# A change to a kernel

A Trainium2 kernel in raw Bass. Each change is traced through the code before it is run; then its result is given, and at the end why.

## The inputs

From the reference program:

~~~python
D_MODEL = 1024
BATCH = 1
SEQ = 512
DEPTH = 2
DEC_BATCH = 8
DEC_SEQ = 8
PAST_LEN = 2048
PAGE_SIZE = 128
N_HEADS = 16
HEAD_DIM = D_MODEL // N_HEADS
KV_HEADS = 2
GROUP = N_HEADS // KV_HEADS
IDX_HEADS = 8
IDX_DIM = 64
TOPK_MAX = 256
WINDOW = 128
N_BUCKETS = 32
MAX_DISTANCE = 128
D_FF = 2688
RMS_EPS = 1e-6
Q_BLOCK = 128
N_A_LAYERS = (DEPTH + 1) // 2
N_B_LAYERS = DEPTH // 2
QW = N_HEADS * HEAD_DIM
KVW = KV_HEADS * HEAD_DIM
A_SPLITS = (QW, QW + KVW, QW + 2 * KVW, QW + 2 * KVW + IDX_HEADS * IDX_DIM,
            QW + 2 * KVW + IDX_HEADS * IDX_DIM + IDX_DIM)
A_IN = A_SPLITS[-1] + IDX_HEADS
B_SPLITS = (QW, QW + KVW)
B_IN = QW + 2 * KVW
NEG = float(np.finfo(np.float32).min)
kernel_name = 'hybrid_dsa_swa_macaron_step'
_drawn_inputs = setup_inputs
def setup_inputs(seed: int = 0) -> dict:
    key = jax.random.key(seed)
    ks = jax.random.split(key, 18)
    n_pages = PAST_LEN // PAGE_SIZE
    n_pool = (5 * DEC_BATCH * n_pages) // 4
    def nrm(k, shape, scale=1.0):
        return jax.random.normal(k, shape, jnp.float32) * scale
    page_table = jax.random.permutation(ks[5], n_pool)[:DEC_BATCH * n_pages].reshape(DEC_BATCH, n_pages).astype(jnp.int32)
    return {
        'x_prompt': nrm(ks[0], (BATCH, SEQ, D_MODEL)),
        'x_sample': nrm(ks[1], (DEC_BATCH, DEC_SEQ, D_MODEL)),
        'cache_kv': nrm(ks[2], (N_A_LAYERS, n_pool, PAGE_SIZE, 2, KV_HEADS, HEAD_DIM)),
        'cache_idx': nrm(ks[3], (N_A_LAYERS, n_pool, PAGE_SIZE, IDX_DIM)),
        'state_win_kv': nrm(ks[4], (N_B_LAYERS, DEC_BATCH, WINDOW, 2, KV_HEADS, HEAD_DIM)),
        'page_table': page_table,
        'rel_bias': nrm(ks[6], (N_BUCKETS, N_HEADS), 0.5),
        'ffn_norm': 1.0 + nrm(ks[7], (DEPTH, 2, D_MODEL), 0.1),
        'ffn_w_gate': nrm(ks[8], (DEPTH, 2, D_MODEL, D_FF), D_MODEL ** -0.5),
        'ffn_w_up': nrm(ks[9], (DEPTH, 2, D_MODEL, D_FF), D_MODEL ** -0.5),
        'ffn_w_down': nrm(ks[10], (DEPTH, 2, D_FF, D_MODEL), D_FF ** -0.5),
        'mix_norm': 1.0 + nrm(ks[11], (DEPTH, D_MODEL), 0.1),
        'a_w_in': nrm(ks[12], (N_A_LAYERS, D_MODEL, A_IN), D_MODEL ** -0.5),
        'a_w_out': nrm(ks[13], (N_A_LAYERS, QW, D_MODEL), QW ** -0.5),
        'b_w_in': nrm(ks[14], (N_B_LAYERS, D_MODEL, B_IN), D_MODEL ** -0.5),
        'b_w_out': nrm(ks[15], (N_B_LAYERS, QW, D_MODEL), QW ** -0.5),
        'b_sinks': nrm(ks[16], (N_B_LAYERS, N_HEADS)),
        'final_norm': 1.0 + nrm(ks[17], (D_MODEL,), 0.1),
    }
def setup_inputs(seed=0):
    import zlib
    import numpy as np
    out = dict(_drawn_inputs(seed))
    spreads = {}
    factors = {'b_sinks': 5.248}
    for name, (base, spread) in spreads.items():
        noise = np.random.default_rng([zlib.crc32(name.encode()), seed]).standard_normal(out[name].shape)
        drawn = base * np.exp(spread * noise) if base else spread * noise
        out[name] = jnp.asarray(drawn.astype(out[name].dtype))
    for name, factor in factors.items():
        out[name] = (out[name] * factor).astype(out[name].dtype)
    return out
~~~

## The kernel

This version passes the check below. Parts that the changes do not touch are left out, as marked.

~~~python
import math
from contextlib import ExitStack
import concourse.bass as bass
import numpy as np
from concourse import mybir
F32 = mybir.dt.float32
F32R = mybir.dt.float32r
BF16 = mybir.dt.bfloat16
ALU = mybir.AluOpType
ACT = mybir.ActivationFunctionType
AX = mybir.AxisListType.X
P = 128
D = 1024
ND = D // P
SEQ = 512
NQT = SEQ // P
NB, NT = 8, 8
NS = NB * NT
TOK = SEQ + NS
HALF = TOK // 2
NTT = -(-TOK // P)
FF = 2688
NF = FF // P
HEADS, HD, KVH = 16, 64, 2
GRP = HEADS // KVH
IH, IDIM = 8, 64
PAST, PAGE = 2048, 128
NPG = PAST // PAGE
NPOOL = 5 * NB * NPG // 4
KEYS = PAST + NT
NEAR = P + NT
TOPK_P = min(256, SEQ // 4)
TOPK_S = min(256, KEYS // 4)
QW, KVW = HEADS * HD, KVH * HD
A_IN = QW + 2 * KVW + IH * IDIM + IDIM + IH
EPS = 1e-6
MASK = -1.0e30
TAKEN = -3.0e38
NBUCK, MAXD = 32, 128
GW = 3 * P
SKEW = HEADS * GW
RING = 3
DB = NF // RING
GU_CHUNKS, DN_CHUNKS = 2 * NF, ND * RING
A_CHUNKS, B_CHUNKS = 1 + IH // 2 + 2 + GRP, 2 + GRP
def layout():
    at, chunk, acc, event = {}, 0, 0, 1
    for name, chunks, accs, events in (
            ("ffn0", GU_CHUNKS + DN_CHUNKS, GU_CHUNKS, 1), ("inA", A_CHUNKS, A_CHUNKS, 0), ("outA", ND, 0, 1),
            ("ffn1", GU_CHUNKS + DN_CHUNKS, GU_CHUNKS, 1), ("ffn2", GU_CHUNKS + DN_CHUNKS, GU_CHUNKS, 1),
            ("inB", B_CHUNKS, B_CHUNKS, 0), ("outB", ND, 0, 1), ("ffn3", GU_CHUNKS + DN_CHUNKS, GU_CHUNKS, 1)):
        at[name] = (chunk, acc, event)
        chunk, acc, event = chunk + chunks, acc + accs, event + events
    return at
class Steps:
    def __init__(self, eng, sem):
        self.eng, self.sem, self.n, self.i, self.per = eng, sem, 0, None, 0
    def mark(self, ins):
        ins.then_inc(self.sem, 1)
        self.n += 1
    def settle(self):
        self.eng.wait_ge(self.sem, self.n if self.i is None else self.i * self.per + self.n)
    def done(self, ins):
        self.mark(ins)
        self.settle()
    def loop(self, i, per):
        self.i, self.per, self.first = i, per, self.n
    def end(self, times):
        assert self.n == self.first + self.per
        self.n, self.i = self.first + self.per * times, None
def mixer_memory(sb, L):
    m = {}
    def mb(c, name, shape, dt=F32):
        m[name] = sb(c, name + L, shape, dt)
    with ExitStack() as c:
        mb(c, "kT", [P, TOK])
# ... lines 77 to 114 left out
                with ExitStack() as c3:
                    mb(c3, "vT", [P, TOK])
                    mb(c3, "kiT", [P, TOK])
                    mb(c3, "qiT", [P, IH // 2, TOK])
                    mb(c3, "qiS", [P, NB, IH, NT])
                    mb(c3, "r", [P, 2, SEQ])
                    mb(c3, "kiw", [P, NTT, IDIM + IH])
                    mb(c3, "wis", [P, NQT, IH])
                    mb(c3, "wbl", [P, NB // 2, NS])
                    mb(c3, "pairm", [P, NB // 2, NS])
                    mb(c3, "cmask", [P, P])
                    mb(c3, "rep", [P, P])
                    mb(c3, "tailm", [NS, NT])
            with ExitStack() as c2:
                mb(c2, "KT", [P, 2, PAST])
                mb(c2, "ps", [P, KEYS])
                mb(c2, "pts", [P, NPG + 1, P])
                mb(c2, "os", [P, P])
        else:
            mb(c, "kv", [P, NB, 2 * KVW])
            mb(c, "qbd", [P, NB, P])
            mb(c, "wm", [P, P])
            mb(c, "wmS", [P, NEAR])
            mb(c, "qT", [P, GRP, TOK])
            mb(c, "strip", [P, KVH, GRP, 2 * P])
            mb(c, "vT", [P, TOK])
            mb(c, "p", [P, 2, KVH, SEQ])
            mb(c, "pt", [P, KVH, NQT, P])
            mb(c, "otok", [P, GRP, KVH, HD])
            mb(c, "KT", [P, 2, P])
            mb(c, "ps", [P, NEAR])
            mb(c, "pts", [P, 2, P])
            mb(c, "os", [P, P])
    return m
def bass_hybrid_step(nc, io):
    at = layout()
    ctx = ExitStack()
    with ctx:
        def sb(c, name, shape, dt=F32):
            return c.enter_context(nc.sbuf_tensor(name, shape, dt))
        def sem(name):
            return ctx.enter_context(nc.semaphore(name))
        X = sb(ctx, "X", [P, ND, TOK])
        XH = sb(ctx, "XH", [P, ND, TOK], F32R)
        XL = sb(ctx, "XL", [P, ND, TOK], F32R)
        WST = [sb(ctx, f"WST{s}", [P, ND * P]) for s in range(RING)]
        WSP = [sb(ctx, f"WSP{s}", [P, 2, ND * P], F32R) for s in range(RING)]
        rstd = sb(ctx, "rstd", [P, TOK])
        ssum = sb(ctx, "ssum", [P, TOK])
        sq = sb(ctx, "sq", [P, TOK])
        ident = sb(ctx, "ident", [P, P])
        identb = sb(ctx, "identb", [P, P], BF16)
        ones = sb(ctx, "ones", [P, P])
        gains = sb(ctx, "gains", [P, 7 * ND])
        warm = sb(ctx, "warm", [P, 3])
        with ExitStack() as c:
            GH = sb(c, "GH", [P, NF, TOK], F32R)
            GL = sb(c, "GL", [P, NF, TOK], F32R)
            gs = sb(c, "gs", [P, 2, TOK])
            us = sb(c, "us", [P, TOK])
        with ExitStack() as c:
            xtok = sb(c, "xtok", [P, NTT, D])
            grows = sb(c, "grows", [7 * ND, P])
            tabx = sb(c, "tabx", [NBUCK + 1, HEADS])
            coef = sb(c, "coef", [NBUCK + 1, GW])
            gvec = sb(c, "gvec", [HEADS, GW])
        mixers = {L: mixer_memory(sb, L) for L in "AB"}
        psum = ctx.enter_context(nc.psum_tensor("psum", [P, 8, SEQ], F32))
        bank = [psum[:, k, :] for k in range(8)]
        PS = [psum[:, 2 * k:2 * k + 2, :] for k in range(4)]
        sample_logits = psum[:, 0:5, :].rearrange("p k c -> p (k c)")
        gscr = nc.dram_tensor("gscr", [P * (SKEW + 1)], F32, kind="Internal")
        stage_in = [sem(f"stage_in{s}") for s in range(RING)]
        w_hi, w_split, w_used = sem("w_hi"), sem("w_split"), sem("w_used")
        acc_evac = sem("acc_evac")
        silu_done, gh_ready = sem("silu_done"), sem("gh_ready")
        x_upd, sq_done, ssum_done = sem("x_upd"), sem("sq_done"), sem("ssum_done")
        xh_done, xl_done = sem("xh_done"), sem("xl_done")
        stat_done, var_done, sd_done, rstd_done = sem("stat_done"), sem("var_done"), sem("sd_done"), sem("rstd_done")
        const_in, x_in, ones_set, xt_done = sem("const_in"), sem("x_in"), sem("ones_set"), sem("xt_done")
        gain_ps, gain_set, g_ps, g_set, g_out = (sem("gain_ps"), sem("gain_set"), sem("g_ps"), sem("g_set"),
                                                 sem("g_out"))
        identb_in = sem("identb_in")
        fin_x, fin_ps, fin_sb = sem("fin_x"), sem("fin_ps"), sem("fin_sb")
        kiw_out, kv_out, y_out = sem("kiw_out"), sem("kv_out"), sem("y_out")
        carried = sem("carried")
        dve_step, act_step = sem("dve_step"), sem("act_step")
        MS = {L: {k: sem(k + L) for k in (
            "mix_in", "strip_in", "kiw_ps", "kiw_sb", "rep_ps", "wbl_set", "qis_set", "kist_in0", "kist_in1",
            "kict_ps", "kic_set", "dots_ps", "r_set", "r_usedS", "r_usedP", "s_evac", "kvt_ps", "kvt_sb",
            "vnew_ps", "vnew_sb", "qbd_set", "pmask_set", "maskS_set", "selb_in", "strip_set", "qk_ps", "nm_set", "p_set", "pt_ps",
            "pt_evac", "pv_ps", "es_in", "es_set", "o_evac", "ot_ps", "ot_evac", "kv_in0", "kv_in1", "ktS_ps",
            "ktS_evac", "qkS_ps", "nmS_set", "psS_set", "ptS_ps", "ptS_evac", "pvS_ps", "esS_in", "esS_set",
            "osS_set", "otS_ps", "otS_evac", "cm_used")} for L in "AB"}
        def used(n):
            return n + 1 + RING
        def over(name):
            n = dict(ffn=GU_CHUNKS + DN_CHUNKS, inA=A_CHUNKS, inB=B_CHUNKS, out=ND)
            return used(at[name][0] + n[name if name in n else name[:3]] - 1)
        def gh_base(name):
            return NF * int(name[3])
        norm_of = {0: 0, 1: 4, 2: 1, 3: 2, 4: 5, 5: 3}
        STAT = PS[3]
        def halves(ap):
            return ap.rearrange("p (h t) -> p h t", h=2)
        def gain(n, d):
            return gains[:, n * ND + d:n * ND + d + 1]
        def acc(k):
            return PS[k % RING][:, :, 0:HALF]
        block = ctx.enter_context(nc.Block())
        @block.sync
        def _(sp):
            def chunk(n, i, per, parts):
                s = n % RING
                sp.wait_ge(w_split, n + 1 + per * i)
                for dst, src in parts(WST[s]):
                    sp.dma_start(dst, src).then_inc(stage_in[s], 16)
            def cols(w, c0, width=P):
                v = w.rearrange("(b p) n -> p b n", p=P)
                def parts(st):
                    d = st[:, 0:ND * width].rearrange("p (b c) -> p b c", b=ND)
                    return [(d[h * 64:h * 64 + 64], v[h * 64:h * 64 + 64, :, bass.ds(c0, width)]) for h in range(2)]
                return parts
            def cols_of_group(w, g):
                v = w.rearrange("(b p) n -> p b n", p=P)
                def parts(st):
                    d = st[:, :].rearrange("p (b n c) -> p b n c", b=ND, n=KVH)
                    return [(d[:, :, n], v[:, :, (n * GRP + g) * HD:(n * GRP + g + 1) * HD]) for n in range(KVH)]
                return parts
            def ffn(name, l, s):
                n0 = at[name][0]
                wg, wu, wd = io["ffn_w_gate"][l, s], io["ffn_w_up"][l, s], io["ffn_w_down"][l, s]
                with sp.Fori(0, NF // RING) as i:
                    for j in range(2 * RING):
                        chunk(n0 + j, i, 2 * RING, cols((wg, wu)[j % 2], (i * RING + j // 2) * P))
                v = wd.rearrange("(q b p) n -> q p b n", q=RING, p=P)
                with sp.Fori(0, ND) as i:
                    for q in range(RING):
                        def parts(st):
                            d = st[:, 0:DB * P].rearrange("p (b c) -> p b c", b=DB)
                            return [(d[h * 64:h * 64 + 64], v[q, h * 64:h * 64 + 64, :, bass.ds(i * P, P)])
                                    for h in range(2)]
                        chunk(n0 + GU_CHUNKS + q, i, RING, parts)
            def project_out(name, w, first, last):
                n0 = at[name][0]
                v = w.rearrange("(n g d) m -> n d g m", n=KVH, d=HD)
                for t in range(first, last):
                    def parts(st):
                        d = st[:, :].rearrange("p (g c) -> p g c", g=GRP)
                        return [(d[n * HD:(n + 1) * HD], v[n, :, :, t * P:(t + 1) * P]) for n in range(KVH)]
                    chunk(n0 + t, 0, 0, parts)
            def kist(b):
                ms = MS["A"]
                if b < 2:
                    sp.wait_ge(w_used, over("ffn0"))
                else:
                    sp.wait_ge(ms["kict_ps"], 2 * (b - 1))
                with sp.Fori(0, NPG) as j:
                    page = sp.value_load(io["page_table"][b:b + 1, bass.ds(j, 1)], min_val=0, max_val=NPOOL - 1)
                    sp.dma_start(mixers["A"]["kist"][:, b % 2, bass.ds(j, 1), :],
                                 io["cache_idx"][0, bass.ds(page, 1)].rearrange("a k d -> k a d"))\
                      .then_inc(ms[f"kist_in{b % 2}"], 16)
            def kv_pages(b):
                ms = MS["A"]
                if b == 0:
                    sp.wait_ge(ms["pmask_set"], NQT - 1)
                elif b == 1:
                    sp.wait_ge(ms["ot_evac"], 2 * NQT)
                else:
                    sp.wait_ge(ms["pvS_ps"], b - 1)
                with sp.Fori(0, NPG) as j:
                    page = sp.value_load(io["page_table"][b:b + 1, bass.ds(j, 1)], min_val=0, max_val=NPOOL - 1)
                    sp.dma_start(mixers["A"][f"kv{b % 2}"][:, bass.ds(j, 1), :],
                                 io["cache_kv"][0, bass.ds(page, 1)].rearrange("a k s n d -> k a (s n d)"))\
                      .then_inc(ms[f"kv_in{b % 2}"], 16)
            ffn("ffn0", 0, 0)
            w = io["a_w_in"][0]
            n0 = at["inA"][0]
            o_qi = QW + 2 * KVW
            todo = [cols(w, o_qi + IH * IDIM, IDIM + IH)] + [cols(w, o_qi + c * P) for c in range(IH // 2)]
            todo += [cols(w, QW), cols(w, QW + KVW)] + [cols_of_group(w, g) for g in range(GRP)]
            for c, parts in enumerate(todo):
                chunk(n0 + c, 0, 0, parts)
                if 2 <= c < 6:
                    kist(2 * (c - 2))
                    kist(2 * (c - 2) + 1)
            project_out("outA", io["a_w_out"][0], 0, RING)
            for b in range(NB):
                kv_pages(b)
            project_out("outA", io["a_w_out"][0], RING, ND)
            ffn("ffn1", 0, 1)
            ffn("ffn2", 1, 0)
            w = io["b_w_in"][0]
            todo = [cols(w, QW), cols(w, QW + KVW)] + [cols_of_group(w, g) for g in range(GRP)]
            for c, parts in enumerate(todo):
                chunk(at["inB"][0] + c, 0, 0, parts)
            project_out("outB", io["b_w_out"][0], 0, ND)
            ffn("ffn3", 1, 1)
        @block.gpsimd
        def _(pool):
            pool.memset(warm[:, 0:1], 0.0).then_inc(w_split, RING)
            pool.memset(warm[:, 1:2], 0.0).then_inc(w_used, RING)
            pool.memset(warm[:, 2:3], 0.0).then_inc(acc_evac, RING)
            pool.dma_start(identb[:, :], io["c_ident"]).then_inc(identb_in, 16)
            def split(n, i, per, width):
                s = n % RING
                k = 0 if i is None else per * i
                pool.wait_ge(stage_in[s], 32 * (n // RING + 1) + (0 if i is None else 32 * (per // RING) * i))
                pool.wait_ge(w_used, n + 1 + k)
                if i is not None:
                    pool.sem_inc(carried, 1)
                nc.gpsimd.tensor_copy(WSP[s][:, 0, 0:width], WST[s][:, 0:width]).then_inc(w_hi, 1)
                pool.wait_ge(w_hi, n + 1 + k)
                nc.gpsimd.tensor_tensor(WSP[s][:, 1, 0:width], WST[s][:, 0:width],
                                        WSP[s][:, 0, 0:width].bitcast(F32), ALU.subtract).then_inc(w_split, 1)
            def ffn(name):
                n0 = at[name][0]
                with pool.Fori(0, NF // RING) as i:
                    for j in range(2 * RING):
                        split(n0 + j, i, 2 * RING, ND * P)
                with pool.Fori(0, ND) as i:
                    for q in range(RING):
                        split(n0 + GU_CHUNKS + q, i, RING, DB * P)
            ffn("ffn0")
            pool.wait_ge(w_used, over("ffn0"))
            pool.dma_start(mixers["A"]["selb"][:, :, :], io["c_selb"].rearrange("s (b r) -> s b r", b=NB))\
                .then_inc(MS["A"]["selb_in"], 16)
            for c in range(A_CHUNKS):
                split(at["inA"][0] + c, None, 0, ND * (IDIM + IH) if c == 0 else ND * P)
            for t in range(ND):
                split(at["outA"][0] + t, None, 0, ND * P)
            ffn("ffn1")
            ffn("ffn2")
            for c in range(B_CHUNKS):
                split(at["inB"][0] + c, None, 0, ND * P)
            for t in range(ND):
                split(at["outB"][0] + t, None, 0, ND * P)
            ffn("ffn3")
        @block.tensor
        def _(pe):
            mm = nc.tensor.matmul
            def mm3(out, slot, b, width, H, L, first, last):
                w = WSP[slot]
                for k, (part, x) in enumerate(((0, H), (0, L), (1, H))):
                    for h in range(2):
                        ins = mm(out[0:width, h, :], w[:, part, b * width:(b + 1) * width],
                                 x[:, h * HALF:(h + 1) * HALF], start=first and k == 0, stop=last and k == 2)
                return ins
            def statistics(e):
                pe.wait_ge(ssum_done, 8 * e + 8)
                for h in range(2):
                    ins = mm(STAT[:, h, 0:HALF], ones[:, :], ssum[:, h * HALF:(h + 1) * HALF], start=True, stop=True)
                ins.then_inc(stat_done, 1)
            def project(n, a, i, per, width):
                k = 0 if i is None else per * i
                pe.wait_ge(w_split, n + 1 + RING + k)
                pe.wait_ge(acc_evac, a + 1 + k)
                for b in range(ND):
                    ins = mm3(acc(a), n % RING, b, width, XH[:, b, :], XL[:, b, :], b == 0, b == ND - 1)
                ins.then_inc(w_used, 1)
            def ffn(name):
                n0, a0, e = at[name]
                pe.wait_ge(xl_done, 8 * e)
                statistics(e - 1)
                with pe.Fori(0, NF // RING) as i:
                    for j in range(2 * RING):
                        project(n0 + j, a0 + j, i, 2 * RING, P)
                aend = a0 + GU_CHUNKS
                pe.wait_ge(acc_evac, aend - 1 + RING)
                with pe.Fori(0, ND // 2) as i:
                    for j in range(2):
                        pe.wait_ge(x_upd, 8 * e + j - 1 + 2 * i)
                        for q in range(RING):
                            n = n0 + GU_CHUNKS + j * RING + q
                            pe.wait_ge(w_split, n + 1 + RING + 2 * RING * i)
                            pe.wait_ge(gh_ready, gh_base(name) + DB * (q + 1))
                            for b in range(DB):
                                ins = mm3(acc(aend + j), n % RING, b, P, GH[:, q * DB + b, :], GL[:, q * DB + b, :],
                                          q == 0 and b == 0, q == RING - 1 and b == DB - 1)
                            ins.then_inc(w_used, 1)
            def project_out(name, aend):
                n0, _, e = at[name]
                for t in range(ND):
                    n = n0 + t
                    if t > 1:
                        pe.wait_ge(x_upd, 8 * e + t - 1)
                    pe.wait_ge(w_split, n + 1 + RING)
                    for b in range(ND):
                        ins = mm3(acc(aend + t % 2), n % RING, b, P, XH[:, b, :], XL[:, b, :], b == 0, b == ND - 1)
                    ins.then_inc(w_used, 1)
# ... lines 405 to 476 left out
            def sample_attention(L, m, ms):
                npg, ktg, ptg, ring = sample_shape(L)
                LG = sample_logits
# ... lines 480 to 484 left out
                def bank_of(kind, b, k):
                    at_ = ring.index((kind, b, k))
                    if at_ > 1:
                        kind0, b0, k0 = ring[at_ - 2]
                        if kind0 == "kt":
                            pe.wait_ge(ms["ktS_evac"], b0 * len(ktg) + k0 + 1)
                        else:
                            pe.wait_ge(ms["ptS_evac"], b0 * len(ptg) + k0 + 1)
                    return bank[5 + at_ % 2]
                def keys(b):
                    if L == "A":
                        pe.wait_ge(ms[f"kv_in{b % 2}"], 16 * NPG * (b // 2 + 1))
                    else:
                        pe.wait_ge(ms["kv_in0"], 16)
                    for k, pages in enumerate(ktg):
                        bk = bank_of("kt", b, k)
                        for c, j in enumerate(pages):
                            src = m[f"kv{b % 2}"][:, j, 0:KVW] if L == "A" else m["kv"][:, b, 0:KVW]
                            ins = nc.tensor.transpose(bk[:, c * P:(c + 1) * P], src, ident[:, :])
                        ins.then_inc(ms["ktS_ps"], 1)
# ... lines 505 to 519 left out
                def weights_transposed(b):
                    pe.wait_ge(ms["psS_set"], b + 1)
                    for k, tiles in enumerate(ptg):
                        bk = bank_of("pt", b, k)
                        for c, j in enumerate(tiles):
                            w = P if j < npg else NT
                            ins = nc.tensor.transpose(bk[0:w, c * P:(c + 1) * P], m["ps"][:, j * P:j * P + w],
                                                      ident[:, :])
                        ins.then_inc(ms["ptS_ps"], 1)
                def values(b):
                    pe.wait_ge(ms["ptS_evac"], len(ptg) * (b + 1))
                    if b:
                        pe.wait_ge(ms["otS_evac"], b)
                    for j in range(npg):
                        v = m[f"kv{b % 2}"][:, j, KVW:2 * KVW] if L == "A" else m["kv"][:, b, KVW:2 * KVW]
                        mm(bank[7][:, 0:P], m["pts"][:, j, :], v, start=j == 0, stop=False)
                    mm(bank[7][:, 0:P], m["pts"][0:NT, npg, :], m["vnew"][:, b, :], start=False, stop=True)\
                        .then_inc(ms["pvS_ps"], 1)
# ... lines 538 to 573 left out
                def weigh(u, k, gr, j):
                    w = SEQ if gr else NT
                    pe.wait_ge(ms["r_set"], u + 1)
                    if j == 0 and k > 1:
                        pe.wait_ge(ms["s_evac"], k - 1)
                    ins = mm(bank[4 + k % 2][0:NS, 0:w], m["wbl"][:, j, :], m["r"][:, u % 2, 0:w],
                             start=j == 0, stop=j == NB // 2 - 1)
                    ins.then_inc(ms["r_usedS"], 1)
# ... lines 582 to 650 left out
            project_out("outA", aend)
            ffn("ffn1")
            ffn("ffn2")
            m, ms = mixers["B"], MS["B"]
# ... lines 655 to 666 left out
            project_out("outB", aend)
            ffn("ffn3")
            pe.wait_ge(x_upd, 8 * 7)
            statistics(6)
# ... lines 671 to 682 left out
        def _(act):
            fn = nc.scalar.activation
            steps = Steps(act, act_step)
            def update(e, deferred=False):
                def high(d):
                    fn(XH[:, d, :], X[:, d, :], ACT.Copy, scale=gain(norm_of[e], d)).then_inc(xh_done, 1)
                for d in range(ND):
                    act.wait_ge(x_upd, 8 * e + d + 1)
                    if e or d:
                        act.wait_ge(ssum_done, 8 * e + d)
                    fn(sq[:, :], X[:, d, :], ACT.Square).then_inc(sq_done, 1)
                    if e in norm_of and not deferred:
                        high(d)
                if deferred:
                    act.wait_ge(w_used, over({2: "outA", 5: "outB"}[e]))
                    for d in range(ND):
                        high(d)
            def root(e):
                act.wait_ge(var_done, e + 1)
                fn(rstd[:, :], rstd[:, :], ACT.Sqrt).then_inc(sd_done, 1)
            def ffn(name):
                n0, a0, e = at[name]
                root(e - 1)
                with act.Fori(0, NF // RING) as i:
                    for j in range(RING):
                        act.wait_ge(acc_evac, RING + a0 + 2 * j + 1 + 2 * RING * i)
                        fn(gs[:, j % 2, :], gs[:, j % 2, :], ACT.Silu).then_inc(silu_done, 1)
            def copy_rows(m, ms, L):
                for t in range(NTT):
                    w = min(P, TOK - t * P)
                    act.wait_ge(ms["kvt_ps"], t + 1)
                    fn(m["kvtok"][0:w, t, :], bank[6 + t % 2][0:w, 0:2 * KVW], ACT.Copy).then_inc(ms["kvt_sb"], 1)
                for h in range(2):
                    act.wait_ge(ms["vnew_ps"], h + 1)
                    fn(m["vnew"][:, 4 * h:4 * h + 4, :],
                       bank[6 + (NTT + h) % 2][0:NT, :].rearrange("t (b c) -> t b c", b=4), ACT.Copy)\
                        .then_inc(ms["vnew_sb"], 1)
                act.wait_ge(ms["kvt_sb"], NTT)
            def attention_loads(m, ms):
                act.wait_ge(g_out, 16)
                act.dma_start(m["strip"].rearrange("p n g x -> p (n g) x"),
                              bass.AP(tensor=gscr, offset=P - 1, ap=[[SKEW, P], [GW, HEADS], [1, 2 * P]]))\
                    .then_inc(ms["strip_in"], 16)
                for h in range(HEADS):
                    act.dma_start(m["biasS"][h * NT:(h + 1) * NT, :],
                                  bass.AP(tensor=gscr, offset=h * GW + P - 1, ap=[[SKEW, NT], [1, NEAR]]))\
                        .then_inc(ms["strip_in"], 16)
            def prompt_attention(L, m, ms):
                units = [(i, g) for i in range(NQT) for g in range(GRP)]
                def exps(u):
                    i, g = units[u]
                    nk = key_range(L, i)[1]
                    act.wait_ge(ms["nm_set"], u + 1)
                    if u > 1:
                        act.wait_ge(ms["pt_ps"], 2 * (u - 1))
                    for n in range(KVH):
                        fn(m["p"][:, u % 2, n, 0:nk], PS[u % 2][:, n, 0:nk], ACT.Exp,
                           bias=m["nm"][:, i, n, g:g + 1], accum_out=m["rs"][:, i, n, g:g + 1])\
                            .then_inc(ms["p_set"], 1)
# ... lines 742 to 747 left out
                        act.wait_ge(ms["pt_ps"], 2 * u + n + 1)
                        if u:
                            act.wait_ge(ms["pv_ps"], 2 * u - 1 + n)
                        fn(m["pt"][:, n, 0:nk // P, :].rearrange("p a b -> p (a b)"), bank[4 + n][:, 0:nk], ACT.Copy)\
                            .then_inc(ms["pt_evac"], 1)
                    if L == "B" and g == GRP - 1:
                        act.wait_ge(ms["es_in"], i + 1)
                        fn(m["es"][:, :, :], m["es"][:, :, :], ACT.Exp).then_inc(ms["es_set"], 1)
            def sample_attention(L, m, ms):
                npg, ktg, ptg, ring = sample_shape(L)
                def keys(b):
                    for k, pages in enumerate(ktg):
                        act.wait_ge(ms["ktS_ps"], b * len(ktg) + k + 1)
                        if b > 1:
                            act.wait_ge(ms["qkS_ps"], b - 1)
                        w = len(pages) * P
                        fn(m["KT"][:, b % 2, pages[0] * P:pages[0] * P + w],
                           bank[5 + ring.index(("kt", b, k)) % 2][:, 0:w], ACT.Copy).then_inc(ms["ktS_evac"], 1)
                keys(0)
                keys(1)
                for b in range(NB):
                    act.wait_ge(ms["nmS_set"], b + 1)
                    if b:
                        act.wait_ge(ms["ptS_ps"], len(ptg) * b)
                    fn(m["ps"][:, 0:npg * PAGE + NT], sample_logits[:, 0:npg * PAGE + NT], ACT.Exp,
                       bias=m["nmS"][:, b:b + 1], accum_out=m["rsS"][:, b:b + 1]).then_inc(ms["psS_set"], 1)
                    if L == "B":
                        fn(m["esS"][:, b:b + 1], m["nsinkS"][:, :], ACT.Exp, scale=-1.0,
                           bias=m["nmS"][:, b:b + 1]).then_inc(ms["esS_set"], 1)
                    if b + 2 < NB:
                        keys(b + 2)
            for dst, src in ((ident[:, :], io["c_ident"]), (grows[0:4 * ND, :], io["ffn_norm"].rearrange(
                    "l s (d p) -> (l s d) p", p=P)), (grows[4 * ND:6 * ND, :], io["mix_norm"].rearrange(
                    "l (d p) -> (l d) p", p=P)), (grows[6 * ND:7 * ND, :], io["final_norm"].rearrange(
                    "(d p) -> d p", p=P)), (tabx[0:NBUCK, :], io["rel_bias"]), (coef[:, :], io["c_coef"])):
                act.dma_start(dst, src).then_inc(const_in, 16)
            for t in range(NTT):
                src = io["x_prompt"][0, t * P:(t + 1) * P, :] if t < NQT else \
                    io["x_sample"].rearrange("b t d -> (b t) d")
                act.dma_start(xtok[0:src.shape[0], t, :], src).then_inc(x_in, 16)
            act.wait_ge(gain_ps, 1)
            fn(gains[:, :], bank[6][:, 0:7 * ND], ACT.Copy).then_inc(gain_set, 1)
            act.wait_ge(g_ps, 1)
            fn(gvec[:, :], bank[7][0:HEADS, 0:GW], ACT.Copy).then_inc(g_set, 1)
            act.wait_ge(g_set, 1)
            act.dma_start(bass.AP(tensor=gscr, offset=0, ap=[[GW, HEADS], [SKEW + 1, P], [1, GW]]),
                          gvec[:, :].unsqueeze(1).to_broadcast([HEADS, P, GW])).then_inc(g_out, 16)
            act.wait_ge(gain_set, 1)
            update(0)
            act.wait_ge(g_out, 16)
            ffn("ffn0")
            update(1)
            m, ms = mixers["A"], MS["A"]
            act.wait_ge(w_used, over("ffn0"))
            act.wait_ge(gh_ready, NF)
            for name, key in (("pairm", "c_pairm"), ("cmask", "c_cmask"), ("rep", "c_rep"), ("tailm", "c_tailm")):
                dst = m[name]
                dst = dst.rearrange("p a b -> p (a b)") if name == "pairm" else dst[:, :]
                act.dma_start(dst, io[key]).then_inc(ms["mix_in"], 16)
            root(1)
            for b in range(NB):
                for h in range(2):
                    act.wait_ge(ms["kict_ps"], 2 * b + h + 1)
                    fn(m["kic"][:, b, 4 * h:4 * h + 4, :].rearrange("p a b -> p (a b)"), bank[6 + h][:, :], ACT.Copy)\
                        .then_inc(ms["kic_set"], 1)
            act.wait_ge(ms["kiw_ps"], 1)
            kw = IDIM + IH
            fn(m["kiw"][:, 0:NQT, :].rearrange("p a b -> p (a b)"), bank[6][:, 0:NQT * kw], ACT.Copy)
            fn(m["kiw"][0:NS, NQT, :], bank[6][0:NS, NQT * kw:NTT * kw], ACT.Copy).then_inc(ms["kiw_sb"], 1)
            act.wait_ge(ms["kiw_sb"], 1)
            act.dma_start(io["new_idx_prompt"][0, 0].rearrange("(t p) d -> p t d", p=P),
                          m["kiw"][:, 0:NQT, 0:IDIM]).then_inc(kiw_out, 16)
            act.dma_start(io["new_idx_sample"][0].rearrange("b t d -> (b t) d"), m["kiw"][0:NS, NQT, 0:IDIM])\
                .then_inc(kiw_out, 16)
            nS = 5 * NB // 2
            for u in range(nS + (NQT - 1) * IH):
                act.wait_ge(ms["dots_ps"], u + 1)
                if 1 < u < nS + 2:
                    act.wait_ge(ms["r_usedS"], u - 1)
                elif u >= nS + 2:
                    act.wait_ge(ms["r_usedP"], u - nS - 1)
                w = (NT if u >= nS - NB // 2 else SEQ) if u < nS else ((u - nS) // IH + 2) * P
                fn(m["r"][:, u % 2, 0:w], bank[6 + u % 2][:, 0:w], ACT.Relu, scale=IDIM ** -0.5)\
                    .then_inc(ms["r_set"], 1)
            copy_rows(m, ms, "A")
            act.dma_start(io["new_kv_prompt"][0, 0].rearrange("(t p) s n d -> p t (s n d)", p=P),
                          m["kvtok"][:, 0:NQT, :]).then_inc(kv_out, 16)
            act.dma_start(io["new_kv_sample"][0].rearrange("b t s n d -> (b t) (s n d)"), m["kvtok"][0:NS, NQT, :])\
                .then_inc(kv_out, 16)
            act.wait_ge(ms["r_usedP"], (NQT - 1) * IH)
            act.wait_ge(ms["cm_used"], NQT - 1)
            act.wait_ge(kiw_out, 32)
            attention_loads(m, ms)
            prompt_attention("A", m, ms)
            sample_attention("A", m, ms)
            act.wait_ge(kv_out, 32)
            update(2, deferred=True)
            ffn("ffn1")
            update(3)
            ffn("ffn2")
            update(4)
            m, ms = mixers["B"], MS["B"]
            act.wait_ge(w_used, over("ffn2"))
            act.wait_ge(gh_ready, 3 * NF)
            act.dma_start(m["kv"][:, :, :], io["state_win_kv"][0].rearrange("b k s n d -> k b (s n d)"))\
                .then_inc(ms["kv_in0"], 16)
            act.dma_start(io["new_win_sample"][0, :, 0:P - NT].rearrange("b k s n d -> b (k s n d)"),
                          io["state_win_kv"][0, :, NT:P].rearrange("b k s n d -> b (k s n d)")).then_inc(kv_out, 16)
            sinks, last = io["b_sinks"][0], io["rel_bias"][NBUCK - 1]
            for dst, src in ((m["wm"][:, :], io["c_wmask"]), (m["wmS"][:, :], io["c_wmaskS"])):
                act.dma_start(dst, src).then_inc(ms["mix_in"], 16)
            with nc.allow_non_contiguous_dma(reason="16 numbers, spread over the rows of the heads"):
                for row, wide, tall in ((sinks, m["nsink"], m["nsinkS"][:, :]), (last, m["es"], m["esS"][:, 0:1])):
                    act.dma_start(wide.rearrange("p n g -> p (n g)"),
                                  bass.AP(tensor=row.tensor, offset=row.offset, ap=[[0, P], [1, HEADS]]))\
                        .then_inc(ms["mix_in"], 16)
                    act.dma_start(tall, bass.AP(tensor=row.tensor, offset=row.offset,
                                                ap=[[1, HEADS], [0, NT], [1, 1]])).then_inc(ms["mix_in"], 16)
            attention_loads(m, ms)
            root(4)
            copy_rows(m, ms, "B")
            act.dma_start(io["new_win_prompt"][0, 0].rearrange("k s n d -> k (s n d)"), m["kvtok"][:, NQT - 1, :])\
                .then_inc(kv_out, 16)
            act.dma_start(io["new_win_sample"][0, :, P - NT:P].rearrange("b k s n d -> b k (s n d)"),
                          m["kvtok"][0:NS, NQT, :]).then_inc(kv_out, 16)
            prompt_attention("B", m, ms)
            sample_attention("B", m, ms)
            act.wait_ge(kv_out, 16 * 5)
            update(5, deferred=True)
            ffn("ffn3")
            update(6)
            root(6)
            for t in range(NTT):
                w = min(P, TOK - t * P)
                for h in range(2):
                    k = 2 * t + h
                    act.wait_ge(fin_ps, k + 1)
                    fn(xtok[0:w, t, h * SEQ:(h + 1) * SEQ], PS[k % 3][0:w, 0, :], ACT.Copy).then_inc(fin_sb, 1)
                act.wait_ge(fin_sb, 2 * t + 2)
                dst = io["y_prompt"][0, t * P:(t + 1) * P, :] if t < NQT else \
                    io["y_sample"].rearrange("b t d -> (b t) d")
                act.dma_start(dst, xtok[0:w, t, :]).then_inc(y_out, 16)
            act.wait_ge(y_out, 16 * NTT)
        @block.vector
        def _(dve):
            tt, stt, ts = nc.vector.tensor_tensor, nc.vector.scalar_tensor_tensor, nc.vector.tensor_scalar
            steps = Steps(dve, dve_step)
            def update(e, scale=1.0, aend=0, used_at=None, deferred=False):
                def low(d):
                    dve.wait_ge(xh_done, 8 * e + d + 1)
                    stt(XL[:, d, :], X[:, d, :], gain(norm_of[e], d), XH[:, d, :].bitcast(F32), ALU.mult, ALU.subtract)\
                        .then_inc(xl_done, 1)
                def rest(d):
                    dve.wait_ge(sq_done, 8 * e + d + 1)
                    if d == 0:
                        nc.vector.tensor_copy(ssum[:, :], sq[:, :]).then_inc(ssum_done, 1)
                    else:
                        dve.wait_ge(ssum_done, 8 * e + d)
                        tt(ssum[:, :], ssum[:, :], sq[:, :], ALU.add).then_inc(ssum_done, 1)
                    if e in norm_of and not deferred:
                        low(d)
                for d in range(ND):
                    if e == 0:
                        dve.wait_ge(xt_done, d + 1)
                        nc.vector.tensor_copy(X[:, d, 0:SEQ], PS[d % RING][:, 0, :])
                        nc.vector.tensor_copy(X[:, d, SEQ:TOK], PS[d % RING][:, 1, 0:NS]).then_inc(x_upd, 1)
                    else:
                        dve.wait_ge(w_used, used_at(d))
                        stt(halves(X[:, d, :]), acc(aend + d % 2), scale, halves(X[:, d, :]), ALU.mult, ALU.add)\
                            .then_inc(x_upd, 1)
                    rest(d)
                if deferred:
                    for d in range(ND):
                        low(d)
            def rms(e):
                dve.wait_ge(stat_done, e + 1)
                ts(halves(rstd[:, :]), STAT[:, :, 0:HALF], 1.0 / D, EPS, ALU.mult, ALU.add).then_inc(var_done, 1)
                dve.wait_ge(sd_done, e + 1)
                nc.vector.reciprocal(rstd[:, :], rstd[:, :]).then_inc(rstd_done, 1)
                dve.wait_ge(rstd_done, e + 1)
            def ffn(name):
                n0, a0, e = at[name]
                rms(e - 1)
                with dve.Fori(0, NF // RING) as i:
                    steps.loop(i, 2 * RING)
                    for j in range(RING):
                        k = 2 * RING * i
                        a, n = a0 + 2 * j, n0 + 2 * j
                        g = gs[:, j % 2, :]
                        dve.wait_ge(w_used, used(n) + k)
                        tt(halves(g), acc(a), halves(rstd[:, :]), ALU.mult).then_inc(acc_evac, 1)
                        dve.wait_ge(w_used, used(n + 1) + k)
                        dve.wait_ge(gh_ready, gh_base(name) + j + RING * i)
                        tt(halves(us[:, :]), acc(a + 1), halves(rstd[:, :]), ALU.mult).then_inc(acc_evac, 1)
                        dve.wait_ge(acc_evac, RING + a + 2 + k)
                        dve.wait_ge(silu_done, gh_base(name) + j + 1 + RING * i)
                        steps.done(tt(us[:, :], us[:, :], g, ALU.mult))
                        f = bass.ds(i * RING + j, 1)
                        steps.done(nc.vector.tensor_copy(GH[:, f, :].rearrange("p a t -> p (a t)"), us[:, :]))
                        tt(GL[:, f, :].rearrange("p a t -> p (a t)"), us[:, :],
                           GH[:, f, :].rearrange("p a t -> p (a t)").bitcast(F32), ALU.subtract).then_inc(gh_ready, 1)
                steps.end(NF // RING)
                dve.wait_ge(gh_ready, gh_base(name) + NF)
                update(e, 0.5, a0 + GU_CHUNKS, lambda d: used(n0 + GU_CHUNKS + RING * d + RING - 1))
            def project(n, a, outs):
                dve.wait_ge(w_used, used(n))
                for k, (rows, dst, factor) in enumerate(outs):
                    src, r = acc(a)[rows], halves(rstd[rows, :])
                    if factor == 1.0:
                        ins = tt(halves(dst), src, r, ALU.mult)
                    else:
                        ins = stt(halves(dst), src, factor, r, ALU.mult, ALU.mult)
                ins.then_inc(acc_evac, 1)
            def block_diagonal(m, ms, aend):
                steps.done(nc.vector.memset(m["qbd"][:, :, :], 0.0))
                dve.wait_ge(acc_evac, aend + RING)
                for n in range(KVH):
                    h = slice(n * HD, (n + 1) * HD)
                    dst = m["qbd"][h].rearrange("p b (n g t) -> p n g b t", n=KVH, g=GRP)[:, n]
                    ins = nc.vector.tensor_copy(dst, m["qT"][h, :, SEQ:TOK].rearrange("p g (b t) -> p g b t", b=NB))
                ins.then_inc(ms["qbd_set"], 1)
            def select(scores, mask, done):
                ts(mask, scores, TAKEN / 2, MASK, ALU.is_gt, ALU.mult).then_inc(done, 1)
            def top8(scores, mx8):
                steps.done(nc.vector.max(mx8, scores))
                if steps.i is not None:
                    dve.sem_inc(carried, 1)
                steps.done(nc.vector.match_replace(scores, mx8, scores, TAKEN))
            def prompt_attention(L, m, ms, between):
                units = [(i, g) for i in range(NQT) for g in range(GRP)]
                def finish(i):
                    dve.wait_ge(ms["p_set"], 2 * GRP * (i + 1))
                    rs, ri = m["rs"][:, i], m["ri"][:, i]
                    if L == "B":
                        dve.wait_ge(ms["es_set"], i + 1)
                        steps.done(tt(rs, rs, m["es"][:, :, :], ALU.add))
                    steps.done(nc.vector.reciprocal(ri, rs))
                    dve.wait_ge(ms["pv_ps"], 2 * GRP * (i + 1))
                    for n in range(KVH):
                        tt(m["otok"][:, :, n, :], bank[6 + n].rearrange("p (g d) -> p g d", g=GRP),
                           m["ri"][:, i, n, :].unsqueeze(2).to_broadcast([P, GRP, HD]), ALU.mult)\
                            .then_inc(ms["o_evac"], 1)
                    for h in range(2):
                        dve.wait_ge(ms["ot_ps"], 2 * i + h + 1)
                        s = (slice(0, P), slice(4 * h, 4 * h + 4), slice(i * P, (i + 1) * P))
                        src = bank[4 + h].rearrange("p (g t) -> p g t", g=4)
                        steps.done(nc.vector.tensor_copy(XH[s], src))
                        tt(XL[s], src, XH[s].bitcast(F32), ALU.subtract).then_inc(ms["ot_evac"], 1)
                for u, (i, g) in enumerate(units):
                    if g == 0:
# ... lines 998 to 1017 left out
            def sample_attention(L, m, ms):
                npg, ktg, ptg, ring = sample_shape(L)
                nk = npg * PAGE + NT
                LG = sample_logits
                def maxima(b):
                    dve.wait_ge(ms["qkS_ps"], b + 1)
                    steps.done(tt(LG[:, nk - NEAR:nk], LG[:, nk - NEAR:nk], m["biasS"][:, :], ALU.add))
                    nm = m["nmS"][:, b:b + 1]
                    ins = nc.vector.tensor_reduce(nm, LG[:, 0:nk], AX, ALU.max, negate=True)
                    if L == "B":
                        steps.done(ins)
                        ins = tt(nm, nm, m["nsinkS"][:, :], ALU.min)
                    ins.then_inc(ms["nmS_set"], 1)
# ... lines 1031 to 1132 left out
            def prompt_top(i):
                if i == 0:
                    dve.wait_ge(ms["strip_in"], 16 * (1 + HEADS))
                if i + 1 < NQT:
                    s = m["scp"][:, i, 0:(i + 2) * P]
                    with dve.Fori(0, TOPK_P // 8) as k:
                        steps.loop(k, 2)
                        top8(s, m["mx8"][:, :])
                    steps.end(TOPK_P // 8)
                    select(s, m["pmask"][:, i, 0:(i + 2) * P], ms["pmask_set"])
# ... lines 1143 to 1150 left out
            update(e, 1.0, a0 + A_CHUNKS, lambda d: used(n1 + d), deferred=True)
            ffn("ffn1")
            ffn("ffn2")
            m, ms = mixers["B"], MS["B"]
# ... lines 1155 to 1173 left out
            update(e, 1.0, a0 + B_CHUNKS, lambda d: used(n1 + d), deferred=True)
            ffn("ffn3")
            rms(6)
            for d in range(ND):
                stt(X[:, d, :], X[:, d, :], gain(6, d), rstd[:, :], ALU.mult, ALU.mult).then_inc(fin_x, 1)
def key_range(L, i):
    first = 0 if L == "A" else max(0, i - 1) * P
    return first, (i + 1) * P - first
def sample_shape(L):
    npg = NPG if L == "A" else 1
    ktg = [list(range(npg))[k:k + 4] for k in range(0, npg, 4)]
    ptg = [list(range(npg + 1))[k:k + 4] for k in range(0, npg + 1, 4)]
    ring = [("kt", b, k) for b in range(2) for k in range(len(ktg))]
    for b in range(NB):
        ring += [("pt", b, k) for k in range(len(ptg))]
        if b + 2 < NB:
            ring += [("kt", b + 2, k) for k in range(len(ktg))]
    return npg, ktg, ptg, ring
def constants():
    p, c = np.arange(P)[:, None], np.arange(P)[None, :]
    coef = np.zeros((NBUCK + 1, GW), np.float32)
    half = NBUCK // 2
    for m in range(GW):
# ... lines 1197 to 1200 left out
        log = np.log(np.float32(max(n, 1)) / np.float32(half)) / np.float32(math.log(MAXD / half))
        bucket = n if n < half else min(half + int(log * np.float32(NBUCK - half)), NBUCK - 1)
        coef[bucket, m] += 1.0
        coef[NBUCK - 1, m] -= 1.0
# ... lines 1205 to 1217 left out
    ns = np.arange(NS)[:, None]
    return {
        "c_ident": np.eye(P, dtype=np.float32), "c_coef": coef, "c_rep": rep,
        "c_pairm": pairm.reshape(P, -1), "c_selb": selb.reshape(NS, -1),
# ... lines 1222 to 1226 left out
N_CONST = 6
N_MIX = {"A": 4, "B": 6}
_OUTS = [("y_prompt", (1, SEQ, D)), ("y_sample", (NB, NT, D)), ("new_kv_prompt", (1, 1, SEQ, 2, KVH, HD)),
# ... lines 1230 to 1232 left out
def kernel(**inputs):
# ... lines 1234 to 1239 left out
    for name, a in given.items():
        arrays[f"in_{name}"] = a
        io[name] = nc.dram_tensor(f"in_{name}", a.shape, mybir.dt.from_np(a.dtype), kind="ExternalInput").ap()
    for name, shape in _OUTS:
        io[name] = nc.dram_tensor(f"out_{name}", shape, F32, kind="ExternalOutput").ap()
    bass_hybrid_step(nc, io)
    r = _run(nc, [arrays], core_ids=[0])
    return tuple(r.results[0][f"out_{name}"] for name, _ in _OUTS)
~~~

## The check

Each version is built for the chip and then run in the instruction-level simulator with its race detector on. The run must end, and the outputs must be finite and agree with the reference within bounds. A version can fail by a data race, a semaphore race, a deadlock, NaN or inf, wrong values, a read of memory that it has not written, or a refusal by the build. The simulator fills memory that was never written with NaN and refuses most reads of bytes that still belong to an earlier tile.

## Change 1, to the kernel above

~~~diff
--- before.py
+++ after.py
@@ -166,7 +166,7 @@
         identb = sb(ctx, "identb", [P, P], BF16)
         ones = sb(ctx, "ones", [P, P])
         gains = sb(ctx, "gains", [P, 7 * ND])
-        warm = sb(ctx, "warm", [P, 3])
+        warm = sb(ctx, "warm", [P, 4])
         with ExitStack() as c:
             GH = sb(c, "GH", [P, NF, TOK], F32R)
             GL = sb(c, "GL", [P, NF, TOK], F32R)
@@ -212,7 +212,7 @@
             n = dict(ffn=GU_CHUNKS + DN_CHUNKS, inA=A_CHUNKS, inB=B_CHUNKS, out=ND)
             return used(at[name][0] + n[name if name in n else name[:3]] - 1)
         def gh_base(name):
-            return NF * int(name[3])
+            return NF * int(name[3]) + 1
         norm_of = {0: 0, 1: 4, 2: 1, 3: 2, 4: 5, 5: 3}
         STAT = PS[3]
         def halves(ap):
@@ -315,6 +315,7 @@
             pool.memset(warm[:, 0:1], 0.0).then_inc(w_split, RING)
             pool.memset(warm[:, 1:2], 0.0).then_inc(w_used, RING)
             pool.memset(warm[:, 2:3], 0.0).then_inc(acc_evac, RING)
+            pool.memset(warm[:, 3:4], 0.0).then_inc(gh_ready, 1)
             pool.dma_start(identb[:, :], io["c_ident"]).then_inc(identb_in, 16)
             def split(n, i, per, width):
                 s = n % RING
@@ -799,7 +800,7 @@
             update(1)
             m, ms = mixers["A"], MS["A"]
             act.wait_ge(w_used, over("ffn0"))
-            act.wait_ge(gh_ready, NF)
+            act.wait_ge(gh_ready, gh_base("ffn1"))
             for name, key in (("pairm", "c_pairm"), ("cmask", "c_cmask"), ("rep", "c_rep"), ("tailm", "c_tailm")):
                 dst = m[name]
                 dst = dst.rearrange("p a b -> p (a b)") if name == "pairm" else dst[:, :]
@@ -848,7 +849,7 @@
             update(4)
             m, ms = mixers["B"], MS["B"]
             act.wait_ge(w_used, over("ffn2"))
-            act.wait_ge(gh_ready, 3 * NF)
+            act.wait_ge(gh_ready, gh_base("ffn3"))
             act.dma_start(m["kv"][:, :, :], io["state_win_kv"][0].rearrange("b k s n d -> k b (s n d)"))\
                 .then_inc(ms["kv_in0"], 16)
             act.dma_start(io["new_win_sample"][0, :, 0:P - NT].rearrange("b k s n d -> b (k s n d)"),
~~~

### Trace

1. The diff, hunk by hunk.
 - `warm` grows from `[P, 3]` to `[P, 4]` F32, 4 more bytes per partition.
 - `gh_base(name)` returns `NF * int(name[3]) + 1`; every wait built on it moves up by one.
 - GpSimd gains `pool.memset(warm[:, 3:4], 0.0).then_inc(gh_ready, 1)`.
 - ACT, before the A constants: `act.wait_ge(gh_ready, NF)` becomes `gh_base("ffn1")`.
 - ACT, before mixer B loads: `3 * NF` becomes `gh_base("ffn3")`.

2. The new memset writes column 3 of `warm`, a column that did not exist before; its neighbours on GpSimd write columns 0, 1, 2 and then start the `identb` DMA. The bytes are disjoint and no printed line reads `warm`. A memset into SBUF is legal on GpSimd. The growth is 4 bytes, and the mixer sizes are partly left out, so no total is formed.

3. The two ACT waits. `gh_base("ffn1")` = 21·1 + 1 = 22, and `gh_base("ffn3")` = 21·3 + 1 = 64. After ffn0, `gh_ready` would hold 1 from GpSimd plus 21 from DVE = 22; after ffn2 it would hold 1 + 63 = 64. Both values still stand for "all GL writes so far", so these two agree with the new offset.

4. Other `gh_ready` waits. PE: `pe.wait_ge(gh_ready, gh_base(name) + DB * (q + 1))`, for ffn0 8, 15, 22 with DB = 7; the last equals 1 + 21. DVE, before writing `us`: `gh_base(name) + j + RING * i`, for ffn0 first trip 1, 2, 3, a middle trip i=3 gives 10, 11, 12, last trip i=6 gives 19, 20, 21. Each equals one plus the GL subtractions already issued, so the meaning is kept. DVE, end: `gh_base(name) + NF` = 22, met.

5. Could the GpSimd increment be confused with a DVE one? The first DVE wait on `gh_ready` asks for 1, when DVE has issued no `gh_ready` increment yet. Only the memset can meet it, and every DVE increment comes after that wait. The increments are thus ordered, and the suspicion closes with `dve.wait_ge(gh_ready, gh_base(name) + j + RING * i)`.

6. Does anything else use `gh_base`? Yes: `dve.wait_ge(silu_done, gh_base(name) + j + 1 + RING * i)`. This is a different semaphore. The only printed increment of `silu_done` is in ACT's `fn(gs[:, j % 2, :], gs[:, j % 2, :], ACT.Silu).then_inc(silu_done, 1)`, and the diff adds none to it. For ffn0, i=0, j=0 the wait now asks for 1 + 0 + 1 + 0 = 2.

7. Can `silu_done` reach 2 while DVE stands there? `at["ffn0"]` is (0, 0, 1), so a0 = 0. `acc_evac` starts at RING = 3 from the memset.
 - DVE j=0: the gate `tt` raises it to 4, the up `tt` to 5. `dve.wait_ge(acc_evac, RING + a + 2 + k)` asks for 5 and passes. Then DVE waits for `silu_done` >= 2.
 - ACT j=0: waits `acc_evac` >= 3 + 0 + 0 + 1 = 4, passes, runs Silu, `silu_done` = 1.
 - ACT j=1: waits `acc_evac` >= 3 + 0 + 2 + 1 = 6.
 - `acc_evac` 6 comes only from DVE's gate `tt` of j=1, which stands behind the blocked wait in DVE's stream. Other printed increments of `acc_evac` are in DVE's `project`, later still.
 So DVE waits for the second Silu, and ACT waits for the DVE instruction that follows. Neither can move.

8. The rest of the machine at that point. PE's `project` for a = 3 needs `acc_evac` >= 4, a = 4 needs 5, a = 5 needs 6, so PE stops after five accumulators. GpSimd then stops at `pool.wait_ge(w_used, n + 1 + k)` and SP at `sp.wait_ge(w_split, ...)`. No other stream supplies `acc_evac` or `silu_done`. The stall does not depend on timing.

9. Does an earlier fault come first? Before ffn0 the stream is the gain and `gvec` setup and `update(0)`, on which none of the altered names acts except `warm` and `gh_ready`, both closed above. Parts of the constants text are left out, but the deciding loop bodies are printed on ACT and DVE.

10. Forecast: the `gh_ready` renumbering is consistent in itself, but the same base counts `silu_done`, which gets no extra increment. In the first trip of ffn0, DVE needs two Silu completions before it issues the product that lets the second Silu start. The cycle is certain on every schedule, so the run is expected to stop there without output.

Verdict before the run: it deadlocks (chance of passing: 2 in 100).

### Result

The version deadlocked.

~~~text
DeadlockException: Deadlock detected!
simulate(): machine quiescent with 42 timeline(s) still parked — deadlock:
  core 0 I-10464: parked on SemWait { wait: SyncWait { sync_type: semaphore, id: 107, ant_name: Some("silu_done"), wait_mode: sem_ge_reg, wait_value: None, wait_reg: Some("DVE_tmp_10461") }, receive_overhead_ns: 7 }
  core 0 I-117: parked on SemWait { wait: SyncWait { sync_type: semaphore, id: 104, ant_name: Some("w_split"), wait_mode: sem_ge_reg, wait_value: None, wait_reg: Some("SP_tmp_114") }, receive_overhead_ns: 0 }
  core 0 I-1285: parked on SemWait { wait: SyncWait { sync_type: semaphore, id: 105, ant_name: Some("w_used"), wait_mode: sem_ge_reg, wait_value: None, wait_reg: Some("Pool_tmp_1282") }, receive_overhead_ns: 8 }
  core 0 I-2206: parked on SemWait { wait: SyncWait { sync_type: semaphore, id: 106, ant_name: Some("acc_evac"), wait_mode: sem_ge_reg, wait_value: None, wait_reg: Some("PE_tmp_2044") }, receive_overhead_ns: 29 }
[cut]
~~~

## Trying a fix

Steps 6 and 7 found this fault: I-10464, parked on `silu_done` through `DVE_tmp_10461`, is the DVE wait there. The other printed parks, on `w_split`, `w_used` and `acc_evac`, follow step 8; the list is then cut. The repair must take the offset out of this wait only.

~~~diff
--- before.py
+++ after.py
@@ -942,5 +942,5 @@
                         tt(halves(us[:, :]), acc(a + 1), halves(rstd[:, :]), ALU.mult).then_inc(acc_evac, 1)
                         dve.wait_ge(acc_evac, RING + a + 2 + k)
-                        dve.wait_ge(silu_done, gh_base(name) + j + 1 + RING * i)
+                        dve.wait_ge(silu_done, gh_base(name) + j + RING * i)
                         steps.done(tt(us[:, :], us[:, :], g, ALU.mult))
                         f = bass.ds(i * RING + j, 1)
~~~

With `gh_base("ffn0")` = 1, the first wait asks for 1, which the first Silu supplies; ffn1 starts at 22, after 21 earlier Silus. All printed `gh_ready` waits already carry the offset. The memset's increment precedes every DVE increment through the first DVE wait for 1. No count or memory size changes further. The remaining risk is a left-out line that uses `gh_base` or `gh_ready`, so a pass is very likely. Chance of passing: 94 in 100.

The patched version passed the check.

The run confirms in the simulator (it was not run on a chip) that taking the offset out of the one `silu_done` wait cures the fault. The memset and the raised `gh_ready` waits stay. "The repair must take the offset out of this wait only" is too strong: by the code, one extra early increment of `silu_done` would fit the shifted wait too; that repair was not run. The forecast's left-out lines raised no fault.

## Why change 1 failed

A base that two counters share may rise only if both counters rise, or if the waits on the other counter drop the extra themselves. This comes from the code: before the change both `gh_ready` and `silu_done` started at zero and rose by `NF` per ffn, so one `gh_base` fitted both.

The cycle uses plain semaphore waits, so a chip would hang too; the Trainium skill's page on debugging hangs names unsatisfiable semaphore waits as a cause.

The trace in hindsight. The forecast was right. Step 6 decided it by finding the second user of `gh_base`, and step 7 closed the cycle; both hold. Step 8's stalls of PE, GpSimd and SP match the parked waits in the message, which does not show their order. The patched version keeps the memset and the raised `gh_ready` waits, so steps 2 to 5 are borne out in the simulator. Step 9 noted left-out parts, but the deadlock did not rest on them.

To carry over. When a helper that computes a semaphore base is shifted to match one extra increment, list every wait built on that helper and check that each one's own semaphore gets the increment too, or that the wait takes the shift back.
